# A change to a kernel

A Trainium2 kernel in Tile. Each change is traced through the code before it is run; then its result is given, and at the end why.

## The inputs

From the reference program:

~~~python
D_MODEL = 1024
BATCH = 1
SEQ = 1024
DEPTH = 1
N_MIXERS = 2
N_ATTN_LAYERS = (DEPTH + N_MIXERS - 1) // N_MIXERS
N_FOURIER_LAYERS = DEPTH // N_MIXERS
N_DIFF_HEADS = 8
DIFF_HEAD_DIM = D_MODEL // N_DIFF_HEADS // 2
DIFF_V_DIM = 2 * DIFF_HEAD_DIM
Q_BLOCK = 128
N_FOURIER_GROUPS = 4
FOURIER_GROUP_DIM = D_MODEL // N_FOURIER_GROUPS
N_EXPERT_GROUPS = 4
EXPERTS_PER_GROUP = 4
N_EXPERTS = N_EXPERT_GROUPS * EXPERTS_PER_GROUP
EXPERT_TOP_K = 2
D_EXPERT = D_MODEL // 2
N_ADA = 6
ADA_INIT_SCALE = 0.5
EPS = 1e-6
kernel_name = "hybrid_diffattn_fnet_hmoe_adaln"
_drawn_inputs = setup_inputs
def setup_inputs(seed: int = 0) -> dict:
    key = jax.random.key(seed)
    ks = jax.random.split(key, 24)
    D = D_MODEL
    def nrm(k, shape, scale):
        return jax.random.normal(k, shape, jnp.float32) * scale
    return {
        "x": nrm(ks[0], (BATCH, SEQ, D), 1.0),
        "c": nrm(ks[1], (BATCH, D), 1.0),
        "ada_w": nrm(ks[2], (DEPTH, D, N_ADA * D), ADA_INIT_SCALE * D ** -0.5),
        "ada_b": nrm(ks[3], (DEPTH, N_ADA * D), 0.02),
        "norm_mix": 1.0 + nrm(ks[4], (DEPTH, D), 0.02),
        "norm_ffn": 1.0 + nrm(ks[5], (DEPTH, D), 0.02),
        "attn_w_in": nrm(ks[6], (N_ATTN_LAYERS, D, 3 * D), D ** -0.5),
        "attn_lam_q1": nrm(ks[7], (N_ATTN_LAYERS, DIFF_HEAD_DIM), 0.1),
        "attn_lam_k1": nrm(ks[8], (N_ATTN_LAYERS, DIFF_HEAD_DIM), 0.1),
        "attn_lam_q2": nrm(ks[9], (N_ATTN_LAYERS, DIFF_HEAD_DIM), 0.1),
        "attn_lam_k2": nrm(ks[10], (N_ATTN_LAYERS, DIFF_HEAD_DIM), 0.1),
        "attn_subln": 1.0 + nrm(ks[11], (N_ATTN_LAYERS, DIFF_V_DIM), 0.02),
        "attn_w_out": nrm(ks[12], (N_ATTN_LAYERS, N_DIFF_HEADS * DIFF_V_DIM, D), (N_DIFF_HEADS * DIFF_V_DIM) ** -0.5),
        "fourier_w_in": nrm(ks[13], (N_FOURIER_LAYERS, D, D), D ** -0.5),
        "fourier_w_out": nrm(ks[14], (N_FOURIER_LAYERS, D, D), D ** -0.5),
        "router_group_w": nrm(ks[15], (DEPTH, D, N_EXPERT_GROUPS), D ** -0.5),
        "router_group_b": nrm(ks[16], (DEPTH, N_EXPERT_GROUPS), 0.01),
        "router_expert_w": nrm(ks[17], (DEPTH, D, N_EXPERT_GROUPS, EXPERTS_PER_GROUP), D ** -0.5),
        "router_expert_b": nrm(ks[18], (DEPTH, N_EXPERT_GROUPS, EXPERTS_PER_GROUP), 0.01),
        "expert_w_gate": nrm(ks[19], (DEPTH, N_EXPERTS, D, D_EXPERT), D ** -0.5),
        "expert_w_up": nrm(ks[20], (DEPTH, N_EXPERTS, D, D_EXPERT), D ** -0.5),
        "expert_w_down": nrm(ks[21], (DEPTH, N_EXPERTS, D_EXPERT, D), D_EXPERT ** -0.5),
        "norm_final": 1.0 + nrm(ks[22], (D,), 0.02),
    }
def setup_inputs(seed=0):
    import zlib
    import numpy as np
    out = dict(_drawn_inputs(seed))
    spreads = {}
    factors = {'norm_mix': 8.0,
     'norm_ffn': 5.288,
     'attn_lam_q1': 41.56,
     'attn_lam_k1': 60.744,
     'attn_lam_q2': 8.0,
     'attn_lam_k2': 8.0,
     'attn_subln': 7.882,
     'router_group_b': 8.0,
     'router_expert_b': 8.0,
     'norm_final': 8.038}
    for name, (base, spread) in spreads.items():
        noise = np.random.default_rng([zlib.crc32(name.encode()), seed]).standard_normal(out[name].shape)
        drawn = base * np.exp(spread * noise) if base else spread * noise
        out[name] = __import__('jax').numpy.asarray(drawn.astype(out[name].dtype))
    for name, factor in factors.items():
        out[name] = (out[name] * factor).astype(out[name].dtype)
    return out
~~~

## The kernel

This version passes the check below. Parts that the changes do not touch are left out, as marked.

~~~python
import concourse.bass as bass
import concourse.tile as tile
from concourse import mybir
F32 = mybir.dt.float32
F32R = mybir.dt.float32r
BF = mybir.dt.bfloat16
F16 = mybir.dt.float16
I32 = mybir.dt.int32
AF = mybir.ActivationFunctionType
OP = mybir.AluOpType
AX = mybir.AxisListType
PSUM = bass.MemoryType.PSUM
DRAM = bass.MemoryType.DRAM
P = 128
S = 1024
D = 1024
KT = D // P
TB = S // P
H = 8
DH = 64
G = 4
E = 4
NE = G * E
F = 512
EPS = 1e-6
LAM_INIT = 0.2
PAD_ROWS = P
def f(ap):
    return ap.bitcast(F32)
def build(tc, x, c, ada_w, ada_b, norm_mix, norm_ffn, w_in, lq1, lk1, lq2, lk2, subln, w_out,
# ... lines 31 to 37 left out
    def bcast(row):
        return row.to_broadcast([P, row.shape[-1]])
    const = tc.alloc_tile_pool(name="const", bufs=1)
    dram = tc.alloc_tile_pool(name="dram", bufs=1, space=DRAM)
    od = dram.tile([H, P, S], F32, name="od")
    h2d = dram.tile([S + PAD_ROWS, D], F32, name="h2d")
    accd = dram.tile([S + PAD_ROWS, D], F32, name="accd")
    modd = dram.tile([4, D], F32, name="modd")
# ... lines 46 to 48 left out
    ident = const.tile([P, P], F32, name="ident")
    ones = const.tile([P, P], F32, name="ones")
    onesm = const.tile([P, P], F32, name="onesm")
    epst = const.tile([P, 1], F32, name="epst")
    cols = const.tile([P, 40], F32, name="cols")
    scol = const.tile([P, KT], F32, name="scol")
    shcol = const.tile([P, KT], F32, name="shcol")
    gcol = const.tile([P, 1], F32, name="gcol")
    nlam = const.tile([P, 1], F32, name="nlam")
    L = const.tile([P, TB, 20], F32, name="L")
    hpool = tc.alloc_tile_pool(name="hT", bufs=1)
    hH = hpool.tile([P, KT, S], F32R, name="hH", tag="hH")
    hL = hpool.tile([P, KT, S], F32R, name="hL", tag="hL")
    wpool = tc.alloc_tile_pool(name="w", bufs=2)
    WB = 2
    negd_pool = tc.alloc_tile_pool(name="negd", bufs=1)
    negd = negd_pool.tile([P, 1920], F16, name="negd")
    ps = tc.alloc_tile_pool(name="ps", bufs=1, space=PSUM)
    st = tc.alloc_tile_pool(name="start", bufs=1)
    def ps_s():
        return ps.tile([P, S], F32, name="S", bufs=2)
    def ps_mm():
        return ps.tile([P, 512], F32, name="mm", bufs=2)
    def ps_tp():
        return ps.tile([P, 4, P], F32, name="tp")
    def ps_av():
        return ps.tile([P, 512], F32, name="av")
    LD = 16
    def ld_tile():
        return st.tile([P, D], F32, name="ld", bufs=LD)
    crow = st.tile([8, P], F32, name="crow")
    nc.sync.dma_start(crow, c.rearrange("b (k p) -> (b k) p", p=P))
    xb = []
    for t in range(TB):
        xt = ld_tile()
        nc.sync.dma_start(xt, x[t * P:(t + 1) * P])
        xb.append(xt)
    rows = st.tile([32, P], F32, name="rows")
# ... lines 87 to 89 left out
    NQ = 4
    QC = D // NQ
    KQ = KT // NQ
    adv = ada_w[:, 0:2 * D].rearrange("(k p) (j n) -> p k j n", p=P, j=2)
    aw = {}
    def load_aw(qt):
        for kh in range(0, KT, 2):
            a = ld_tile().rearrange("p (k j n) -> p k j n", k=2, j=2)
            for j in range(2):
                nc.sync.dma_start(a[:, :, j], adv[:, kh:kh + 2, j, qt * QC:(qt + 1) * QC])
            for i in range(2):
                aw[qt, kh + i] = a[:, i]
    Q, K, V = {}, {}, {}
    WS = {}
    def load_raw_w(h, m, raw=None):
        if raw is None:
            raw = wpool.tile([P, KT, P], F32, name="wraw", bufs=2)
        n0 = m * D + h * P
        nc.sync.dma_start(raw, w_in[:, :, n0:n0 + P])
        return raw
    def split_w(h, m, raw, pool=None, eng=nc.gpsimd):
        nb = 1 if pool else 2
        wh = (pool or wpool).tile([P, KT, P], F32R, name="wh", bufs=nb)
        wl = (pool or wpool).tile([P, KT, P], F32R, name="wl", bufs=nb)
        nc.scalar.copy(wh, raw)
        eng.tensor_tensor(wl, raw, f(wh), op=OP.subtract)
        WS[h, m] = (wh, wl)
    def load_split(h, m):
        split_w(h, m, load_raw_w(h, m))
# ... lines 119 to 121 left out
    idn = st.tile([P, P], F32, name="idn")
# ... lines 123 to 125 left out
    nc.vector.tensor_scalar(ident, idn, 0.0, None, op0=OP.is_equal)
    nc.gpsimd.memset(onesm, 1.0 / P)
    nc.gpsimd.iota(negd, pattern=[[-1, 1920]], base=896, channel_multiplier=1, allow_small_or_imprecise_dtypes=True)
    condc = const.tile([P, KT], F32, name="condc")
    cond = st.tile([P, KT], F32, name="cond")
# ... lines 131 to 134 left out
    xT = st.tile([P, KT, S], F32, name="xT")
    ss = st.tile([P, TB], F32, name="ss")
    rst = st.tile([P, TB], F32, name="rst")
    def square(t):
        nc.scalar.activation(ps_s(), xb[t], AF.Square, accum_out=ss[:, t:t + 1])
    def macc_step(qt, k):
        a = aw[qt, k]
        if k == 0:
            MA[qt] = st.tile([P, 2, QC], F32, name="macc", bufs=1)
            nc.vector.tensor_scalar(MA[qt], a, condc[:, 0:1], None, op0=OP.mult)
        else:
            nc.vector.scalar_tensor_tensor(MA[qt], a, condc[:, k:k + 1], MA[qt], op0=OP.mult, op1=OP.add)
    MA = {}
# ... lines 148 to 162 left out
        nc.scalar.activation(r, r, AF.Exp, scale=-0.5)
        nc.gpsimd.tensor_scalar(xb[t], xb[t], r, 1.0, op0=OP.mult, op1=OP.mult)
# ... lines 165 to 210 left out
    def chain_mm(pq, h, m, ch, k):
        wh, wl = WS[h, m]
        n = slice(ch * 512, (ch + 1) * 512)
        for i, (w, t) in enumerate(((wh, hH), (wh, hL), (wl, hH))):
            nc.tensor.matmul(pq, w[:, k], t[:, k, n], start=(k == 0 and i == 0), stop=(k == KT - 1 and i == 2))
            yield
    def quarter_chains(qt, ms, at=None):
        for k in range(qt * KQ, (qt + 1) * KQ):
            if at and k == qt * KQ + 1:
                at()
            for i in range(3):
                for m, ch in ms:
                    wh, wl = WS[0, m]
                    w, t = ((wh, hH), (wl, hH), (wh, hL))[i]
                    nc.tensor.matmul(chains[m, ch], w[:, k], t[:, k, ch * 512:(ch + 1) * 512],
                                     start=(k == 0 and i == 0), stop=(k == KT - 1 and i == 2))
# ... lines 227 to 240 left out
    lamv = st.tile([P, 4, DH], F32, name="lamv")
    for i, a in enumerate((lq1, lk1, lq2, lk2)):
        nc.sync.dma_start(lamv[:, i], bcast(a))
    lsum = st.tile([P, 2], F32, name="lsum")
    for i in range(2):
        lj = st.tile([P, DH], F32, name="lj")
# ... lines 247 to 251 left out
    zr = st.tile([P, 256], F32, name="zr")
# ... lines 253 to 257 left out
    at = tc.alloc_tile_pool(name="attn", bufs=1, reuse_waits="tile")
    at2 = tc.alloc_tile_pool(name="attn2", bufs=1, side="right", reuse_waits="tile")
    def evac_q(h, ch, pq):
        sc = DH ** -0.5 * 2.0 ** (h + 1)
        a = at.tile([P, 2, 512], F32R, name="Q", bufs=3)
        nc.scalar.activation(a[0:64, 0], pq[0:64], AF.Copy, scale=sc)
        nc.scalar.activation(a[64:128, 1], pq[64:128], AF.Copy, scale=sc)
        nc.vector.scalar_tensor_tensor(a[64:128, 0], pq[0:64], sc, f(a[0:64, 0]), op0=OP.mult, op1=OP.subtract)
        nc.vector.scalar_tensor_tensor(a[0:64, 1], pq[64:128], sc, f(a[64:128, 1]), op0=OP.mult, op1=OP.subtract)
        Q[h, ch] = a
    def evac_k(h, ch, pk):
        if ch == 0:
            K[h, 0] = at.tile([P, 3, S], F32R, name="K", bufs=2)
# ... lines 271 to 281 left out
    def evac_v(h, ch, pv):
        vt = at.tile([P, 512], F32, name="vt")
        nc.scalar.copy(vt, pv)
        return vt
    def finish_v(h, ch, vt):
        pt = ps_mm()
        for i in range(4):
            nc.tensor.transpose(pt[:, i * P:(i + 1) * P], vt[:, i * P:(i + 1) * P], ident)
            yield
        v = at.tile([P, 2, 512], F32R, name="V", bufs=4)
        nc.scalar.copy(v[:, 0], pt)
        nc.vector.tensor_tensor(v[:, 1], pt, f(v[:, 0]), op=OP.subtract)
        V[h, ch] = v
    def mm_gen(h, m, ch):
        pq = ps_mm()
        for k in range(KT):
            yield from chain_mm(pq, h, m, ch, k)
        return pq
# ... lines 300 to 325 left out
    def fill(n):
        while n > 0 and fill_q and fill_q[0][0] <= now[0]:
            try:
                next(fill_q[0][1])
                n -= 1
            except StopIteration:
                fill_q.pop(0)
    def until(d, key):
        while key not in d:
            fill(1)
    def qk(h, qb):
# ... lines 337 to 354 left out
        for m in range(2):
            e = at2.tile([P, S], F32, name="E", bufs=4)
            mn = at2.tile([P, 1], F32, name="mn", bufs=4)
# ... lines 358 to 360 left out
            sm = at2.tile([P, 1], F32, name="sm", bufs=4)
            nc.scalar.activation(e, e, AF.Exp, bias=mn, scale=-1.0, accum_out=sm)
            r = at2.tile([P, 1], F32, name="r", bufs=4)
# ... lines 364 to 366 left out
        r2 = at2.tile([P, 1], F32, name="r2", bufs=4)
# ... lines 368 to 371 left out
    AT = {}
    def tr(h, qb, a, kk):
        if qb % 2 == 0 and kk == 0:
            AT[h, qb // 2] = (at2.tile([P, KT, 256], F32R, name="aH", bufs=2),
                              at2.tile([P, KT, 256], F32R, name="aL", bufs=2))
        th, tl = AT[h, qb // 2]
        q = slice((qb % 2) * P, (qb % 2) * P + P)
        pt = ps_tp()
# ... lines 380 to 385 left out
    def av(h, qp):
# ... lines 387 to 397 left out
        sq = at2.tile([P, 256], F32, name="sq", bufs=2)
        nc.scalar.activation(sq, o, AF.Square)
        return h, qp, po, sq
    def av_norm(h, qp, po, sq):
        o = po[:, 0:256]
        ms = po[:, 256:512]
        nc.tensor.matmul(ms, onesm, sq, start=True, stop=True)
        nc.scalar.activation(sq, ms, AF.Ln, bias=epst)
        nc.scalar.activation(sq, sq, AF.Exp, scale=-0.5)
        on = at2.tile([P, 256], F32, name="on", bufs=2)
        nc.vector.scalar_tensor_tensor(on, o, gcol, sq, op0=OP.mult, op1=OP.mult)
        nc.sync.dma_start(od[h, :, qp * 256:(qp + 1) * 256], on)
    def mod_gen():
        for j in range(8):
            c0 = 2 * D + j * 512
            acc = at2.tile([P, 512], F32, name="macc2")
            aws = []
            for k in range(KT):
                a = at2.tile([P, 512], F32, name="aw2", bufs=2)
# ... lines 417 to 422 left out
            bb = at2.tile([1, 512], F32, name="bb", tag="aw2", bufs=2)
# ... lines 424 to 428 left out
    A = {}
# ... lines 430 to 446 left out
    def post_consts():
        cst = at.tile([P, 3, D], F32, name="K", bufs=2)
        g1b, sh2b, s2b = (cst[:, i] for i in range(3))
        nfb = at.tile([P, D], F32, name="V", bufs=4)
        nc.sync.dma_start(g1b, bcast(modd[0:1]))
        nc.sync.dma_start(sh2b, bcast(modd[1:2]))
        nc.sync.dma_start(s2b, bcast(modd[2:3]))
        nc.sync.dma_start(nfb, bcast(norm_ffn))
        nc.vector.scalar_tensor_tensor(s2b, s2b, 1.0, nfb, op0=OP.add, op1=OP.mult)
        return g1b, sh2b, s2b
    def router_bias():
        srow = at2.tile([8, P], F32, name="srow", tag="on", bufs=2)
        nc.sync.dma_start(srow, modd[1:2].rearrange("b (k p) -> (b k) p", p=P))
        pt = ps_tp().rearrange("p a b -> p (a b)")
        nc.tensor.transpose(pt[:, 0:8], srow, ident[0:8, 0:8])
        shc = at2.tile([P, KT], F32, name="shc", tag="sq", bufs=2)
        nc.vector.tensor_copy(shc, pt[:, 0:8])
        sw = at2.tile([P, KT, 20], F32, name="sw", tag="on", bufs=2)
# ... lines 465 to 469 left out
    WO = []
    def load_wo(h):
        if not WO:
            WO.append(hpool.tile([P, H, D], F32R, name="woH", tag="hH"))
            WO.append(hpool.tile([P, H, D], F32R, name="woL", tag="hL"))
        wr = wpool.tile([P, D], F32, name="wraw", bufs=2)
        nc.sync.dma_start(wr, w_out[:, h])
        nc.scalar.copy(WO[0][:, h], wr)
        nc.gpsimd.tensor_tensor(WO[1][:, h], wr, f(WO[0][:, h]), op=OP.subtract)
    def post_gen(cst):
        g1b, sh2b, s2b = cst
        st = {}
        def load(t):
            tk = slice(t * P, (t + 1) * P)
            orw = wpool.tile([P, H, P], F32, name="wraw", bufs=2)
            nc.sync.dma_start(orw, od.rearrange("h p t -> p h t")[:, :, tk])
            oH = wpool.tile([P, H, P], F32R, name="wh", bufs=2)
            oL = wpool.tile([P, H, P], F32R, name="wl", bufs=2)
            nc.scalar.copy(oH, orw)
            nc.vector.tensor_tensor(oL, orw, f(oH), op=OP.subtract)
            st[t] = [oH, oL]
        def chunk(t, n):
# ... lines 492 to 505 left out
            else:
                nc.scalar.activation(rst, sq[:, 1:2], AF.Ln, scale=1.0 / D, bias=sq[:, 0:1])
                nc.scalar.activation(rst, rst, AF.Exp, scale=-0.5)
                nc.sync.dma_start(accd[t * P:(t + 1) * P], xt)
        def trans(t, kk, pt=None):
            a = st[t][2]
            if kk == 0:
                st[t].append(at.tile([P, KT, P], F32, name="Q", bufs=3))
            h2T = st[t][6]
            if pt is None:
                pt = ps_tp() if kk == 0 else ps_av().rearrange("p (a b) -> p a b", b=P)
            for i in range(4):
                k = kk * 4 + i
                nc.tensor.transpose(pt[:, i], a[:, k * P:(k + 1) * P], ident)
                yield
            nc.scalar.copy(h2T[:, kk * 4:kk * 4 + 4], pt)
        def write_h2(t):
            a, rst = st[t][2], st[t][5]
            nc.vector.scalar_tensor_tensor(a, a, rst, sh2b, op0=OP.mult, op1=OP.add)
            nc.sync.dma_start(h2d[t * P:(t + 1) * P], a)
        def router(t, ks, pl):
            h2T = st[t][6]
            for k in ks:
                nc.tensor.matmul(pl, h2T[:, k], wr20[:, k], start=(k == 0), stop=(k == KT - 1))
                yield
            if k == KT - 1:
                nc.vector.scalar_tensor_tensor(L[:, t], pl, st[t][5], br20, op0=OP.mult, op1=OP.add)
        def pl_tp():
            return ps_tp().rearrange("p a b -> p (a b)")[:, 0:20]
        load(0)
        for t in range(TB):
            if t + 1 < TB:
                while now[0] < 7 * 8 + 2 * ((t + 1) // 2) + 4 and now[0] < 64:
                    yield
                load(t + 1)
            tg, nb = ("V", 4) if t % 2 else ("Q", 3)
            xt = at.tile([P, D], F32, name="xt", tag="V", bufs=4)
            nc.sync.dma_start(xt, x[t * P:(t + 1) * P])
            st[t] += [at.tile([P, D], F32, name="hrow", tag=tg, bufs=nb), xt,
                      const.tile([P, 2], F32, name="s2", bufs=2), const.tile([P, 1], F32, name="r2", bufs=2)]
# ... lines 546 to 571 left out
        a = st[t][2]
        nc.scalar.activation(a, a, AF.Copy, scale=st[t][5])
        nc.gpsimd.tensor_tensor(a, a, sh2b, op=OP.add)
        nc.sync.dma_start(h2d[t * P:(t + 1) * P], a)
        last_order.__exit__(None, None, None)
    wr20 = const.tile([P, KT, 20], F32, name="wr20")
    nc.sync.dma_start(wr20[:, :, 0:4], rgw[0].rearrange("(k p) g -> p k g", p=P))
    nc.sync.dma_start(wr20[:, :, 4:20], rew[0].rearrange("(k p) g e -> p k (g e)", p=P))
    br20 = const.tile([P, 20], F32, name="br20")
# ... lines 581 to 588 left out
    for i, (h, qb) in enumerate(seq):
        now[0] = i
        if h == H - 1 and qb == 2:
            until(Q, (h, 1))
        if h == H - 1 and qb in (2, 3):
            for j in range(4):
                load_wo((qb - 2) * 4 + j)
# ... lines 596 to 612 left out
        if i >= 2:
            for _ in range(2 if i % 4 == 0 else 1):
                next(mods, None)
        if qb % 2 == 1:
            pend = (h, qb // 2)
    WP = {}
    NP = 12
    NSLOT = 16
    HP = 100
    NRAW = 8
    NEARLY = 3
    CNT = 62
    PRV = (90, 96, 102, 100, 106, 200, 201, 201)
    PRV2 = (90, 96, 102, 200, 200, 201, 201, 201)
    FIN = (-1, 92, 201)
    SPL = (0, 0, 0, 0, 40, 50, 60, 70, 80, 90, 100, 110)
    RAW = {}
    def load_raw(e, i):
        raw = mwr.tile([P, 1024], F32, name="wraw", bufs=NRAW)
        if i < 8:
            src = (wg if i % 2 == 0 else wu)[0, e].rearrange("(k p) n -> p k n", p=P)
            hf, kk = i // 4, (i // 2) % 2
            nc.sync.dma_start(raw.rearrange("p (k n) -> p k n", k=4),
                              src[:, kk * 4:kk * 4 + 4, hf * 256:hf * 256 + 256])
        else:
            nc.sync.dma_start(raw, wd[0, e, (i - 8) * P:(i - 7) * P])
        RAW[e, i] = raw
    nslot = [0]
    def slot_tiles():
        pool, nb = (mwr, NEARLY) if nslot[0] % NSLOT < NEARLY else (mw, NSLOT - NEARLY)
        nslot[0] += 1
        return [pool.tile([P, 1024], F32R, name=n, bufs=nb) for n in ("whi", "wlo")]
    def split_hi(e, i):
        high, low = slot_tiles()
        nc.scalar.copy(high, RAW[e, i])
        WP[e, i] = (high, low)
    def split_lo(e, i, eng=None):
        high, low = WP[e, i]
        eng = eng or (nc.gpsimd if i in ((6, 7) if e == NE - 1 else (2, 3)) else nc.vector)
        eng.tensor_tensor(low, RAW.pop((e, i)), f(high), op=OP.subtract)
    def split_piece(e, i):
        split_hi(e, i)
        split_lo(e, i)
    nraw, nsplit = [0], [0]
    def raw_to(n):
        while nraw[0] < min(n, NE * NP):
            load_raw(*divmod(nraw[0], NP))
            nraw[0] += 1
    def split_to(n):
        while nsplit[0] < min(n, NE * NP):
            split_piece(*divmod(nsplit[0], NP))
            nsplit[0] += 1
            raw_to(nsplit[0] + NRAW)
# ... lines 666 to 671 left out
    mwr = tc.alloc_tile_pool(name="moewr", bufs=1, side="right", reuse_waits="tile")
# ... lines 673 to 684 left out
    mp = tc.alloc_tile_pool(name="moe", bufs=1, reuse_waits="tile")
    mps = tc.alloc_tile_pool(name="moep", bufs=1, space=PSUM, reuse_waits="tile")
    mw = tc.alloc_tile_pool(name="moew", bufs=1, reuse_waits="tile")
    iop = mp.tile([P, P], F32, name="iop", tag="xa")
    nc.gpsimd.iota(iop, pattern=[[1, P]], base=0, channel_multiplier=-1, allow_small_or_imprecise_dtypes=True)
    scr2 = mp.tile([P, D], F32, name="scr2", tag="xb")
    ut = scr2[:, 256:320].bitcast(BF)
# ... lines 692 to 694 left out
    io1 = mp.tile([P, 2 * P], BF, name="io1")
    nc.gpsimd.iota(io1, pattern=[[1, 2 * P]], base=1, channel_multiplier=0, allow_small_or_imprecise_dtypes=True)
    pri = mp.tile([P, 4], F32, name="pri")
    nc.gpsimd.iota(pri, pattern=[[-1, 4]], base=4, channel_multiplier=0, allow_small_or_imprecise_dtypes=True)
    pj = mp.tile([P, 1], F32, name="pj")
    nc.gpsimd.iota(pj, pattern=[[0, 1]], base=S, channel_multiplier=1, allow_small_or_imprecise_dtypes=True)
    njn = mp.tile([P, 1], F32, name="njn")
    nc.gpsimd.iota(njn, pattern=[[0, 1]], base=0, channel_multiplier=-1, allow_small_or_imprecise_dtypes=True)
    g2b = mp.tile([P, D], F32, name="g2b")
    nc.scalar.dma_start(g2b, bcast(modd[3:4]))
    mhalf = mp.tile([P, 1], F32, name="mhalf")
    nc.gpsimd.memset(mhalf, -0.5)
    v = nc.vector
    scr = mp.tile([P, D], F32, name="scr", tag="yo")
    used = [0]
    def rtile(n, *shape, dt=F32):
        m = 1
        for d in shape:
            m *= d
        w = m if dt == F32 else m // 2
        a = scr[:, used[0]:used[0] + w]
        used[0] += w
# ... lines 717 to 719 left out
        if len(shape) == 1:
            return a
        names = ["d%d" % i for i in range(len(shape))]
        return a.rearrange("p (%s) -> p %s" % (" ".join(names), " ".join(names)),
                           **{k: d for k, d in zip(names[1:], shape[1:])})
    prib = pri[:, None, :].to_broadcast([P, TB, 4])
    def first_max(name, src, mx):
        v.tensor_reduce(mx, src, axis=AX.X, op=OP.max)
        o = rtile(name, TB, 4)
        wm = rtile(name + "w", TB)
        v.tensor_tensor(o, src, mx[:, :, None].to_broadcast([P, TB, 4]), op=OP.is_equal)
        yield o
        v.tensor_tensor(o, o, prib, op=OP.mult)
        v.tensor_reduce(wm, o, axis=AX.X, op=OP.max)
        yield
        v.tensor_tensor(o, o, wm[:, :, None].to_broadcast([P, TB, 4]), op=OP.is_equal)
        yield
    aux = mp.tile([P, TB, NE, 6], BF, name="aux")
    ti = scr2[:, 0:P].rearrange("p (t e) -> p t e", t=TB)
    nc.gpsimd.iota(ti, pattern=[[0, TB], [0, NE]], base=0, channel_multiplier=1,
                   allow_small_or_imprecise_dtypes=True)
    nc.gpsimd.tensor_copy(aux[:, :, :, 0], ti)
    ti2 = scr2[:, P:2 * P].rearrange("p (t e) -> p t e", t=TB)
    nc.gpsimd.iota(ti2, pattern=[[P, TB], [0, NE]], base=-S, channel_multiplier=0,
                   allow_small_or_imprecise_dtypes=True)
    nc.gpsimd.tensor_copy(aux[:, :, :, 1], ti2)
    nc.gpsimd.memset(aux[:, :, :, 2], 1.0)
    moe_order = tc.manual_schedule(engines={mybir.EngineType.Activation, mybir.EngineType.DVE,
                                            mybir.EngineType.Pool})
# ... lines 749 to 754 left out
    ge = rtile("ge", TB, 4)
    v.tensor_tensor(ge, gl, gmax[:, :, None].to_broadcast([P, TB, 4]), op=OP.subtract)
    nc.scalar.activation(ge, ge, AF.Exp)
    next(fm)
# ... lines 759 to 763 left out
    es = rtile("es", TB, E)
    v.tensor_reduce(es, t16.rearrange("p t g e -> p t e g"), axis=AX.X, op=OP.add)
    v.tensor_reduce(gw, ge, axis=AX.X, op=OP.add)
    fm = first_max("o1", es, m1)
    o1 = next(fm)
# ... lines 769 to 771 left out
    lim = rtile("lim", TB, E)
    v.tensor_scalar(lim, o1, 0.5, -3.0e38, op0=OP.subtract, op1=OP.mult)
    v.tensor_tensor(es, es, lim, op=OP.min)
    fm = first_max("o2", es, m2)
    o2 = next(fm)
    v.tensor_tensor(d2, m2, m1, op=OP.subtract)
    nc.scalar.activation(d2, d2, AF.Exp)
    next(fm)
# ... lines 780 to 783 left out
    v.tensor_scalar(w1, d2, 1.0, None, op0=OP.add)
    mkb = rtile("mkb", TB, NE, dt=BF)
    v.tensor_tensor(mkb.rearrange("p t (g e) -> p t g e", g=G), oGb, t4[:, :, None, :].to_broadcast([P, TB, G, E]),
                    op=OP.mult)
    ppos = mps.tile([P, TB, NE], F32, name="idx")
    nc.tensor.matmul(ppos, ut, mkb, start=True, stop=False)
    for t in range(TB - 1):
        nc.tensor.matmul(ppos[:, t + 1:], ob, mkb[:, t:t + 1].to_broadcast([P, TB - 1 - t, NE]),
                         start=False, stop=(t == TB - 2))
    v.reciprocal(w1, w1)
    v.tensor_tensor(w1, w1, gw, op=OP.mult)
    v.tensor_tensor(d2, d2, w1, op=OP.mult)
    pos1 = mp.tile([P, TB, NE], F32, name="pos1")
    v.scalar_tensor_tensor(pos1, ppos, 1.0, mkb, op0=OP.add, op1=OP.mult)
    pcnt = mps.tile([P, NE], F32, name="idx")
    for t in range(TB):
        nc.tensor.matmul(pcnt, ob, mkb[:, t], start=(t == 0), stop=(t == TB - 1))
    cnt = mp.tile([P, NE], I32, name="cnt")
    gates = rtile("gates", TB, G, E)
    gr = gates.rearrange("p t g e -> p t (g e)")
    def gate_parts():
        ew = rtile("ew", TB, E)
        v.tensor_tensor(ew, o1, w1[:, :, None].to_broadcast([P, TB, E]), op=OP.mult)
        v.tensor_tensor(t4, o2, d2[:, :, None].to_broadcast([P, TB, E]), op=OP.mult)
        v.tensor_tensor(ew, ew, t4, op=OP.add)
        v.tensor_tensor(gates, oGb, ew[:, :, None, :].to_broadcast([P, TB, G, E]), op=OP.mult)
        for i in range(3):
            v.tensor_copy(aux[:, :, :, 3 + i], gr)
            if i < 2:
                v.tensor_tensor(gr, gr, aux[:, :, :, 3 + i], op=OP.subtract)
    def slots(e, nb, base=None, eng=nc.gpsimd):
        n = nb * P
        if base is None:
            oh = mp.tile([P, TB, n], BF, name="oh")
        else:
            oh = mp.tile([P, TB, n], BF, name="ohl", tag="hid", bufs=2)
        if base is None:
            for t in range(TB):
                eng.tensor_scalar(oh[:, t, :n], io1[:, :n], pos1[:, t, e:e + 1], None, op0=OP.is_equal)
        else:
            for t in range(TB):
                v.tensor_scalar(oh[:, t, :n], io1[:, :n], base, pos1[:, t, e:e + 1], op0=OP.add, op1=OP.is_equal)
        return oh
    def slots_mm(e, nb, oh):
        pi = mps.tile([P, 2, 6], F32, name="idx")
        for b in range(nb):
            for t in range(TB):
                nc.tensor.matmul(pi[:, b], oh[:, t, b * P:(b + 1) * P], aux[:, t, e], start=(t == 0), stop=(t == TB - 1))
        ax = mp.tile([P, 2, 6], F32, name="ax", bufs=2)
        v.tensor_copy(ax[:, :nb], pi[:, :nb])
        tt = mp.tile([P, 2, 4], F32, name="tt", bufs=4)
        idx = mp.tile([P, 2], I32, name="ix", bufs=4)
        v.tensor_scalar(tt[:, :nb, 0], ax[:, :nb, 2], njn, pj, op0=OP.mult, op1=OP.add)
        v.tensor_tensor(tt[:, :nb, 1], ax[:, :nb, 0], ax[:, :nb, 1], op=OP.add)
        v.tensor_tensor(idx[:, :nb], tt[:, :nb, 0], tt[:, :nb, 1], op=OP.add)
        v.tensor_tensor(tt[:, :nb, 2], ax[:, :nb, 3], ax[:, :nb, 4], op=OP.add)
        v.tensor_tensor(tt[:, :nb, 3], tt[:, :nb, 2], ax[:, :nb, 5], op=OP.add)
        return idx, tt
    def gather(idx, b, tag):
        xg = mp.tile([P, D], F32, name="xg" + tag, tag=tag)
        nc.gpsimd.indirect_dma_start(out=xg, out_offset=None, in_=h2d,
                                     in_offset=bass.IndirectOffsetOnAxis(ap=idx[:, b:b + 1], axis=0))
        return xg
    def xpose(xg, XT=None):
        if XT is None:
            XT = mp.tile([P, 2, KT, P], F32R, name="XT", bufs=2)
        for kk in range(2):
            pt = mps.tile([P, 4, P], F32, name="xt", bufs=2)
            for i in range(4):
                k = kk * 4 + i
                nc.tensor.transpose(pt[:, i], xg[:, k * P:(k + 1) * P], ident)
                yield
            r = slice(kk * 4, kk * 4 + 4)
            with tc.high_priority(offset=HP):
                nc.scalar.copy(XT[:, 0, r], pt)
                v.tensor_tensor(XT[:, 1, r], pt, f(XT[:, 0, r]), op=OP.subtract)
        return XT
    def run(g):
        try:
            while True:
                next(g)
        except StopIteration as r:
            return r.value
    PB = []
    nfin, yo14, ix14, ss14, jk = [None], [None], [None], [None], [None]
    def acc_rows(e, ix):
        xc = PB[3] if e == NE - 2 else mp.tile([P, D], F32, name="xc", tag="xa")
        nc.gpsimd.indirect_dma_start(out=xc, out_offset=None, in_=accd,
                                     in_offset=bass.IndirectOffsetOnAxis(ap=ix, axis=0))
        return xc
    def out_rows(ix, o):
        nc.gpsimd.indirect_dma_start(out=out, out_offset=bass.IndirectOffsetOnAxis(ap=ix, axis=0),
                                     in_=o, in_offset=None, bounds_check=S - 1, oob_is_err=False)
    def rstd_of(ss):
        nc.gpsimd.tensor_scalar(ss[:, 0:1], ss[:, 0:1], 1.0 / D, EPS, op0=OP.mult, op1=OP.add)
        nc.gpsimd.tensor_tensor(ss[:, 1:2], ss[:, 0:1], mhalf, op=OP.pow)
        return ss[:, 1:2]
    def ss_tile():
        return mp.tile([P, 2], F32, name="ss", bufs=8)
    def finish14(step=None):
        xc, yo = PB[3], yo14[0]
        if step in (0, None):
            nc.gpsimd.tensor_tensor(xc, xc, yo, op=OP.add)
        if step in (1, None):
            ss14[0] = ss_tile()
            nc.scalar.activation(yo, xc, AF.Square, accum_out=ss14[0][:, 0:1])
            rstd_of(ss14[0])
        if step in (2, None):
            v.scalar_tensor_tensor(xc, xc, ss14[0][:, 1:2], nfin[0], op0=OP.mult, op1=OP.mult)
            out_rows(ix14[0], xc)
    def finish15(ix, py, yo, xc):
        sq = ss_tile()
        for i in range(2):
            h = slice(i * 512, (i + 1) * 512)
            v.tensor_tensor(yo[:, h], py[i], g2b[:, h], op=OP.mult)
            v.tensor_tensor(xc[:, h], xc[:, h], yo[:, h], op=OP.add)
            nc.scalar.activation(py[i], xc[:, h], AF.Square, accum_out=sq[:, i:i + 1])
            if i == 0:
                nc.scalar.activation(sq[:, 0:1], sq[:, 0:1], AF.Identity, scale=1.0 / D, bias=epst)
        v.tensor_tensor(yo, xc, nfin[0], op=OP.mult)
        r = sq[:, 1:2]
        nc.scalar.activation(r, r, AF.Ln, scale=1.0 / D, bias=sq[:, 0:1])
        nc.scalar.activation(r, r, AF.Exp, scale=-0.5)
        nc.scalar.activation(yo[:, 0:512], yo[:, 0:512], AF.Copy, scale=r)
        v.tensor_scalar(yo[:, 512:1024], yo[:, 512:1024], r, None, op0=OP.mult)
        out_rows(ix, yo)
    def norm_load(t, p):
        nc.sync.dma_start(p, accd[t * P:(t + 1) * P])
    def norm_sum(t, p):
        SS[t] = ss_tile()
        nc.scalar.activation(jk[0], p, AF.Square, accum_out=SS[t][:, 0:1])
        rstd_of(SS[t])
    def norm_store(t, p):
        v.scalar_tensor_tensor(p, p, SS[t][:, 1:2], nfin[0], op0=OP.mult, op1=OP.mult)
        nc.sync.dma_start(out[t * P:(t + 1) * P], p)
    SS = {}
    def block(e, XT, idx, tt, b, hooks=()):
        hooks = list(hooks)
        count = [0]
        ix = idx[:, b:b + 1]
        xc = []
        if e >= NE - 2:
            hooks = sorted(hooks + [(62, lambda: xc.append(acc_rows(e, ix)))], key=lambda hk: hk[0])
        py = [mps.tile([P, 512], F32, name="py%d" % i) for i in range(2)]
        def step():
            while hooks and hooks[0][0] <= count[0]:
                hooks.pop(0)[1]()
            count[0] += 1
        def gu(hf):
            pg = mps.tile([P, 2, 256], F32, name="gu", bufs=2)
            for k in range(KT):
                for xi, wi in ((0, 0), (0, 1), (1, 0)):
                    for i in range(2):
                        step()
                        nc.tensor.matmul(pg[:, i], XT[:, xi, k], WP[e, hf * 4 + (k // 4) * 2 + i][wi].rearrange("p (k n) -> p k n", k=4)[:, k % 4],
                                         start=(k == 0 and xi == 0 and wi == 0 and i == 0),
                                         stop=(k == KT - 1 and xi == 1 and i == 1), skip_group_check=True)
                        yield
            sl = mp.tile([P, 256], F32, name="sl")
            with tc.high_priority(offset=HP):
                nc.scalar.activation(sl, pg[:, 0], AF.Silu)
                v.scalar_tensor_tensor(sl, sl, tt[:, b, 3:4], pg[:, 1], op0=OP.mult, op1=OP.mult)
            return sl
        def hid(sl):
            ph = mps.tile([P, 2, P], F32, name="tp")
            for i in range(2):
                nc.tensor.transpose(ph[:, i], sl[:, i * P:(i + 1) * P], ident)
            hT = mp.tile([P, 2, 2, P], F32R, name="hid", bufs=2)
            with tc.high_priority(offset=HP):
                nc.scalar.copy(hT[:, 0], ph)
                v.tensor_tensor(hT[:, 1], ph, f(hT[:, 0]), op=OP.subtract)
            return hT
        def down(hf, hT):
            for n in range(2):
                ns = slice(n * 512, (n + 1) * 512)
                for i in range(2):
                    for xi, wi in ((0, 0), (0, 1), (1, 0)):
                        step()
                        nc.tensor.matmul(py[n], hT[:, xi, i], WP[e, 8 + hf * 2 + i][wi][:, ns],
                                         start=(hf == 0 and i == 0 and xi == 0 and wi == 0),
                                         stop=(hf == 1 and i == 1 and xi == 1), skip_group_check=True)
        s0 = run(gu(0))
        g1 = gu(1)
        for _ in range(20):
            next(g1)
        h0 = hid(s0)
        s1 = run(g1)
        down(0, h0)
        h1 = hid(s1)
        if e == NE - 1:
            nc.scalar.preload_act_table_set("natural_log_exp_and_others")
        for count[0] in (200, 201):
            step()
        down(1, h1)
        yo = yo14[0] if e == NE - 2 else mp.tile([P, D], F32, name="yo")
        if e == NE - 1:
            finish15(ix, py, yo, xc[0])
            return
        v.tensor_tensor(yo[:, 0:512], py[0], g2b[:, 0:512], op=OP.mult)
        nc.scalar.copy(yo[:, 512:1024], py[1])
        nc.gpsimd.tensor_tensor(yo[:, 512:1024], yo[:, 512:1024], g2b[:, 512:1024], op=OP.mult)
        nc.gpsimd.indirect_dma_start(out=accd, out_offset=bass.IndirectOffsetOnAxis(ap=ix, axis=0),
                                     in_=yo, in_offset=None, compute_op=OP.add)
        if e == NE - 2:
            nc.gpsimd.tensor_copy(ix14[0], ix)
    oh = slots(0, 2, eng=v)
    v.tensor_copy(cnt, pcnt)
    gate_parts()
    ns = {0: slots_mm(0, 2, oh)}
    XG = {(0, 0): gather(ns[0][0], 0, "xa"), (0, 1): gather(ns[0][0], 1, "xb")}
    oh = slots(1, 2, eng=v)
    for i in range(NEARLY, NRAW):
        split_hi(0, i)
# ... lines 997 to 1000 left out
    XT = run(xpose(XG[0, 0]))
    ns[1] = slots_mm(1, 2, oh)
    XG[1, 0] = gather(ns[1][0], 0, "xa")
    split_to(NP)
    bs = mp.tile([P, 1], F32, name="bs")
    cnts = {}
    for e in range(NE):
        idx, tt = ns[e]
        def load_cnt(e=e):
            cnts[e] = nc.values_load(cnt[0:1, e:e + 1], min_val=0, max_val=S)
        hooks = [(CNT, load_cnt)]
        if e + 1 < NE:
            xp = [None]
            def xpose_half(e=e, xp=xp):
                if xp[0] is None:
                    xp[0] = xpose(XG[e + 1, 0])
                    for _ in range(4):
                        next(xp[0])
                else:
                    xp[0] = run(xp[0])
            hooks += [(90, xpose_half), (200, xpose_half)]
        if e + 2 < NE:
            oh = slots(e + 2, 2)
            def smm(e=e, oh=oh):
                ns[e + 2] = slots_mm(e + 2, 2, oh)
            def gat(e=e):
                XG[e + 2, 0] = gather(ns[e + 2][0], 0, "xa")
            hooks += [(107, smm), (201, gat)]
        s0 = nsplit[0]
        for j in range(NP):
            n = NP * e + NSLOT - NP + j + 1
            if e == NE - 2 and n > NP * (e + 1) + 2:
                continue
            hooks.append((SPL[j], lambda n=n: split_to(n)))
        if e == NE - 2:
            nfin[0] = mp.tile([P, D], F32, name="nfin", tag="oh")
            nc.sync.dma_start(nfin[0], bcast(norm_final.rearrange("(b n) -> b n", b=1)))
            yo14[0] = jk[0] = mp.tile([P, D], F32, name="yo14", tag="yo")
            ix14[0] = mp.tile([P, 1], I32, name="ix14")
            def loads():
                PB.extend(f(a) for _ in range(2) for a in slot_tiles())
                for t in range(3):
                    norm_load(t, PB[t])
            hooks.append((51, loads))
            for t in range(3):
                hooks.append((PRV[t], lambda t=t: norm_sum(t, PB[t])))
                hooks.append((PRV[t], lambda t=t: norm_store(t, PB[t])))
        if e == NE - 1:
            def loads():
                for t in range(3):
                    norm_load(3 + t, PB[t])
                for t in range(2):
                    PB.append(mwr.tile([P, D], F32, name="wraw", bufs=NRAW))
                    norm_load(6 + t, PB[4 + t])
                jk[0] = mwr.tile([P, D], F32, name="wraw", bufs=NRAW)
            hooks.append((48, loads))
            for i in range(3):
                hooks.append((FIN[i], lambda i=i: finish14(i)))
            for t in range(3, TB):
                hooks.append((PRV[t], lambda t=t: norm_sum(t, PB[t - 3 if t < 6 else t - 2])))
                hooks.append((PRV2[t], lambda t=t: norm_store(t, PB[t - 3 if t < 6 else t - 2])))
        hooks.sort(key=lambda hk: hk[0])
        block(e, XT, idx, tt, 0, hooks)
        n = cnts[e]
        tc.no_sync_barrier()
        with tc.If(n > P):
            block(e, run(xpose(XG[e, 1], XT)), idx, tt, 1, [(20, finish14)] if e == NE - 2 else ())
            tc.no_sync_barrier()
            with tc.If(n > 2 * P):
                v.memset(bs, float(2 * P))
                with tc.For_i(2 * P, n, P):
                    ix, tx = slots_mm(e, 1, slots(e, 1, base=bs))
                    xc = gather(ix, 0, "xa" if e == NE - 2 else "yo")
                    block(e, run(xpose(xc, XT)), ix, tx, 0, [(20, finish14)] if e == NE - 2 else ())
                    v.tensor_scalar(bs, bs, float(P), None, op0=OP.add)
        if e + 1 < NE:
            XG[e + 1, 1] = gather(ns[e + 1][0], 1, "xb")
            XT = xp[0]
    moe_order.__exit__(None, None, None)
    mw.release()
    mwr.release()
    mps.release()
    mp.release()
    pe_order.__exit__(None, None, None)
    dram.release()
    const.release()
_INS = ["x", "c", "ada_w", "ada_b", "norm_mix", "norm_ffn", "attn_w_in", "attn_lam_q1", "attn_lam_k1",
        "attn_lam_q2", "attn_lam_k2", "attn_subln", "attn_w_out", "router_group_w", "router_group_b",
        "router_expert_w", "router_expert_b", "expert_w_gate", "expert_w_up", "expert_w_down", "norm_final"]
def kernel(**inputs):
    import numpy as np
    import concourse.bacc as bacc
    from concourse.bass_utils import run_bass_kernel_spmd
    nc = bacc.Bacc("TRN2", target_bir_lowering=False, num_devices=1)
    arrays, args = {}, []
    for name in _INS:
        a = np.ascontiguousarray(inputs[name])
        arrays["in_" + name] = a
        args.append(nc.dram_tensor("in_" + name, a.shape, mybir.dt.from_np(a.dtype), kind="ExternalInput").ap())
    o = nc.dram_tensor("out_0", (1, S, D), F32, kind="ExternalOutput").ap()
    with tile.TileContext(nc) as tc:
        build(tc, *args, o)
    r = run_bass_kernel_spmd(nc, [arrays], core_ids=[0])
    return r.results[0]["out_0"]
~~~

## The check

Each version is built for the chip and then run in the instruction-level simulator with its race detector on. The run must end, and the outputs must be finite and agree with the reference within bounds. A version can fail by a data race, a semaphore race, a deadlock, NaN or inf, wrong values, a read of memory that it has not written, or a refusal by the build. The simulator fills memory that was never written with NaN and refuses most reads of bytes that still belong to an earlier tile. Tile gives a tile its slot at its first write; tiles of one tag take their slots in the order in which the code first writes them, while other ready work may be reordered; a deadlock over slots is found when the kernel is built.

## Change 1, to the kernel above

~~~diff
--- before.py
+++ after.py
@@ -622,6 +622,7 @@
     NRAW = 8
     NEARLY = 3
     CNT = 62
+    M2 = 64
     PRV = (90, 96, 102, 100, 106, 200, 201, 201)
     PRV2 = (90, 96, 102, 200, 200, 201, 201, 201)
     FIN = (-1, 92, 201)
@@ -812,7 +813,7 @@
             if i < 2:
                 v.tensor_tensor(gr, gr, aux[:, :, :, 3 + i], op=OP.subtract)
     def slots(e, nb, base=None, eng=nc.gpsimd):
-        n = nb * P
+        n = P + M2 if nb == 2 else P
         if base is None:
             oh = mp.tile([P, TB, n], BF, name="oh")
         else:
@@ -827,10 +828,14 @@
     def slots_mm(e, nb, oh):
         pi = mps.tile([P, 2, 6], F32, name="idx")
         for b in range(nb):
+            m = M2 if b else P
             for t in range(TB):
-                nc.tensor.matmul(pi[:, b], oh[:, t, b * P:(b + 1) * P], aux[:, t, e], start=(t == 0), stop=(t == TB - 1))
+                nc.tensor.matmul(pi[:m, b], oh[:, t, b * P:b * P + m], aux[:, t, e], start=(t == 0), stop=(t == TB - 1))
         ax = mp.tile([P, 2, 6], F32, name="ax", bufs=2)
-        v.tensor_copy(ax[:, :nb], pi[:, :nb])
+        if nb == 2:
+            nc.gpsimd.memset(ax[M2:, 1], 0.0)
+            v.tensor_copy(ax[:M2, 1], pi[:M2, 1])
+        v.tensor_copy(ax[:, 0], pi[:, 0])
         tt = mp.tile([P, 2, 4], F32, name="tt", bufs=4)
         idx = mp.tile([P, 2], I32, name="ix", bufs=4)
         v.tensor_scalar(tt[:, :nb, 0], ax[:, :nb, 2], njn, pj, op0=OP.mult, op1=OP.add)
@@ -841,8 +846,9 @@
         return idx, tt
     def gather(idx, b, tag):
         xg = mp.tile([P, D], F32, name="xg" + tag, tag=tag)
-        nc.gpsimd.indirect_dma_start(out=xg, out_offset=None, in_=h2d,
-                                     in_offset=bass.IndirectOffsetOnAxis(ap=idx[:, b:b + 1], axis=0))
+        m = M2 if b else P
+        nc.gpsimd.indirect_dma_start(out=xg[:m], out_offset=None, in_=h2d,
+                                     in_offset=bass.IndirectOffsetOnAxis(ap=idx[:m, b:b + 1], axis=0))
         return xg
     def xpose(xg, XT=None):
         if XT is None:
@@ -857,6 +863,13 @@
             with tc.high_priority(offset=HP):
                 nc.scalar.copy(XT[:, 0, r], pt)
                 v.tensor_tensor(XT[:, 1, r], pt, f(XT[:, 0, r]), op=OP.subtract)
+        return XT
+    def xpose_small(xg, XT):
+        pt = mps.tile([P, KT, M2], F32, name="xt", bufs=2)
+        for k in range(KT):
+            nc.tensor.transpose(pt[:, k], xg[:M2, k * P:(k + 1) * P], ident[:M2, :M2])
+        nc.scalar.copy(XT[:, 0, :, 0:M2], pt)
+        v.tensor_tensor(XT[:, 0, :, M2:], pt, f(XT[:, 0, :, 0:M2]), op=OP.subtract)
         return XT
     def run(g):
         try:
@@ -891,16 +904,23 @@
         if step in (2, None):
             v.scalar_tensor_tensor(xc, xc, ss14[0][:, 1:2], nfin[0], op0=OP.mult, op1=OP.mult)
             out_rows(ix14[0], xc)
-    def finish15(ix, py, yo, xc):
+    def finish15(ix, py, yo, xc, small):
         sq = ss_tile()
+        if small:
+            yo, xc, py, sq = yo[:M2], xc[:M2], [a[:M2] for a in py], sq[:M2]
+        nf = nfin[0][:M2] if small else nfin[0]
+        ep = epst[:M2] if small else epst
         for i in range(2):
             h = slice(i * 512, (i + 1) * 512)
-            v.tensor_tensor(yo[:, h], py[i], g2b[:, h], op=OP.mult)
+            if small:
+                v.tensor_tensor(yo[:, h], yo[:, h], g2b[:M2, h], op=OP.mult)
+            else:
+                v.tensor_tensor(yo[:, h], py[i], g2b[:, h], op=OP.mult)
             v.tensor_tensor(xc[:, h], xc[:, h], yo[:, h], op=OP.add)
             nc.scalar.activation(py[i], xc[:, h], AF.Square, accum_out=sq[:, i:i + 1])
             if i == 0:
-                nc.scalar.activation(sq[:, 0:1], sq[:, 0:1], AF.Identity, scale=1.0 / D, bias=epst)
-        v.tensor_tensor(yo, xc, nfin[0], op=OP.mult)
+                nc.scalar.activation(sq[:, 0:1], sq[:, 0:1], AF.Identity, scale=1.0 / D, bias=ep)
+        v.tensor_tensor(yo, xc, nf, op=OP.mult)
         r = sq[:, 1:2]
         nc.scalar.activation(r, r, AF.Ln, scale=1.0 / D, bias=sq[:, 0:1])
         nc.scalar.activation(r, r, AF.Exp, scale=-0.5)
@@ -917,10 +937,13 @@
         v.scalar_tensor_tensor(p, p, SS[t][:, 1:2], nfin[0], op0=OP.mult, op1=OP.mult)
         nc.sync.dma_start(out[t * P:(t + 1) * P], p)
     SS = {}
-    def block(e, XT, idx, tt, b, hooks=()):
+    def block(e, XT, idx, tt, b, hooks=(), small=None):
         hooks = list(hooks)
         count = [0]
         ix = idx[:, b:b + 1]
+        xs, small = small, small is not None
+        R = M2 if small else P
+        terms = ((0, 0), (0, 1)) if small else ((0, 0), (0, 1), (1, 0))
         xc = []
         if e >= NE - 2:
             hooks = sorted(hooks + [(62, lambda: xc.append(acc_rows(e, ix)))], key=lambda hk: hk[0])
@@ -932,36 +955,42 @@
         def gu(hf):
             pg = mps.tile([P, 2, 256], F32, name="gu", bufs=2)
             for k in range(KT):
-                for xi, wi in ((0, 0), (0, 1), (1, 0)):
+                for xi, wi in terms:
                     for i in range(2):
                         step()
                         nc.tensor.matmul(pg[:, i], XT[:, xi, k], WP[e, hf * 4 + (k // 4) * 2 + i][wi].rearrange("p (k n) -> p k n", k=4)[:, k % 4],
                                          start=(k == 0 and xi == 0 and wi == 0 and i == 0),
-                                         stop=(k == KT - 1 and xi == 1 and i == 1), skip_group_check=True)
+                                         stop=(k == KT - 1 and (xi, wi) == terms[-1] and i == 1), skip_group_check=True)
                         yield
             sl = mp.tile([P, 256], F32, name="sl")
+            if small:
+                lo = xs[:R, hf * 512:(hf + 1) * 512].rearrange("p (i n) -> p i n", i=2)
+                nc.scalar.copy(lo, pg[R:])
+                v.tensor_tensor(lo, lo, pg[:R], op=OP.add)
+                pg = lo
             with tc.high_priority(offset=HP):
-                nc.scalar.activation(sl, pg[:, 0], AF.Silu)
-                v.scalar_tensor_tensor(sl, sl, tt[:, b, 3:4], pg[:, 1], op0=OP.mult, op1=OP.mult)
+                nc.scalar.activation(sl[:R], pg[:R, 0], AF.Silu)
+                v.scalar_tensor_tensor(sl[:R], sl[:R], tt[:R, b, 3:4], pg[:R, 1], op0=OP.mult, op1=OP.mult)
             return sl
         def hid(sl):
             ph = mps.tile([P, 2, P], F32, name="tp")
             for i in range(2):
-                nc.tensor.transpose(ph[:, i], sl[:, i * P:(i + 1) * P], ident)
+                nc.tensor.transpose(ph[:, i, :R], sl[:R, i * P:(i + 1) * P], ident[:R, :R])
             hT = mp.tile([P, 2, 2, P], F32R, name="hid", bufs=2)
+            hi, lo = (hT[:, 0, :, :R], hT[:, 0, :, R:]) if small else (hT[:, 0], hT[:, 1])
             with tc.high_priority(offset=HP):
-                nc.scalar.copy(hT[:, 0], ph)
-                v.tensor_tensor(hT[:, 1], ph, f(hT[:, 0]), op=OP.subtract)
+                nc.scalar.copy(hi, ph[:, :, :R])
+                v.tensor_tensor(lo, ph[:, :, :R], f(hi), op=OP.subtract)
             return hT
         def down(hf, hT):
             for n in range(2):
                 ns = slice(n * 512, (n + 1) * 512)
                 for i in range(2):
-                    for xi, wi in ((0, 0), (0, 1), (1, 0)):
+                    for xi, wi in terms:
                         step()
                         nc.tensor.matmul(py[n], hT[:, xi, i], WP[e, 8 + hf * 2 + i][wi][:, ns],
                                          start=(hf == 0 and i == 0 and xi == 0 and wi == 0),
-                                         stop=(hf == 1 and i == 1 and xi == 1), skip_group_check=True)
+                                         stop=(hf == 1 and i == 1 and (xi, wi) == terms[-1]), skip_group_check=True)
         s0 = run(gu(0))
         g1 = gu(1)
         for _ in range(20):
@@ -976,14 +1005,22 @@
             step()
         down(1, h1)
         yo = yo14[0] if e == NE - 2 else mp.tile([P, D], F32, name="yo")
+        if small:
+            for n in range(2):
+                ns = slice(n * 512, (n + 1) * 512)
+                nc.scalar.copy(yo[:R, ns], py[n][R:])
+                v.tensor_tensor(yo[:R, ns], yo[:R, ns], py[n][:R], op=OP.add)
         if e == NE - 1:
-            finish15(ix, py, yo, xc[0])
+            finish15(ix[:R], py, yo, xc[0], small)
             return
-        v.tensor_tensor(yo[:, 0:512], py[0], g2b[:, 0:512], op=OP.mult)
-        nc.scalar.copy(yo[:, 512:1024], py[1])
-        nc.gpsimd.tensor_tensor(yo[:, 512:1024], yo[:, 512:1024], g2b[:, 512:1024], op=OP.mult)
-        nc.gpsimd.indirect_dma_start(out=accd, out_offset=bass.IndirectOffsetOnAxis(ap=ix, axis=0),
-                                     in_=yo, in_offset=None, compute_op=OP.add)
+        if small:
+            nc.gpsimd.tensor_tensor(yo[:R], yo[:R], g2b[:R], op=OP.mult)
+        else:
+            v.tensor_tensor(yo[:, 0:512], py[0], g2b[:, 0:512], op=OP.mult)
+            nc.scalar.copy(yo[:, 512:1024], py[1])
+            nc.gpsimd.tensor_tensor(yo[:, 512:1024], yo[:, 512:1024], g2b[:, 512:1024], op=OP.mult)
+        nc.gpsimd.indirect_dma_start(out=accd, out_offset=bass.IndirectOffsetOnAxis(ap=ix[:R], axis=0),
+                                     in_=yo[:R], in_offset=None, compute_op=OP.add)
         if e == NE - 2:
             nc.gpsimd.tensor_copy(ix14[0], ix)
     oh = slots(0, 2, eng=v)
@@ -1064,11 +1101,11 @@
         n = cnts[e]
         tc.no_sync_barrier()
         with tc.If(n > P):
-            block(e, run(xpose(XG[e, 1], XT)), idx, tt, 1, [(20, finish14)] if e == NE - 2 else ())
+            block(e, xpose_small(XG[e, 1], XT), idx, tt, 1, [(20, finish14)] if e == NE - 2 else (), XG[e, 1])
             tc.no_sync_barrier()
-            with tc.If(n > 2 * P):
-                v.memset(bs, float(2 * P))
-                with tc.For_i(2 * P, n, P):
+            with tc.If(n > P + M2):
+                v.memset(bs, float(P + M2))
+                with tc.For_i(P + M2, n, P):
                     ix, tx = slots_mm(e, 1, slots(e, 1, base=bs))
                     xc = gather(ix, 0, "xa" if e == NE - 2 else "yo")
                     block(e, run(xpose(xc, XT)), ix, tx, 0, [(20, finish14)] if e == NE - 2 else ())
~~~

### Trace

1. Hunks in order.
 - `M2 = 64`: a new constant.
 - `slots`: `n` becomes 192 for `nb == 2` and 128 otherwise; touches tags "oh" and "hid".
 - `slots_mm`: the second group writes `pi[:64, 1]`; `ax` is filled by a Pool memset and two DVE copies.
 - `gather`: 64 rows for `b` = 1, tag "xb".
 - `xpose_small`: one PSUM tile of tag "xt"; writes `XT[:, 0]`, hi in columns 0:64 and lo in 64:128.
 - `finish15`: 64-row views.
 - `block`: `xs`, `R`, `terms`; scratch in `xs`; changes to `sl`, `ph`, `hT`, `py`, `yo`.
 - Tail of `block`: 64-row scatter and multiply.
 - Main loop: small second block; overflow from 192.

2. Slot numbering. `pos1` is 1-based. Block 0 takes 1..128, block 1 takes `io1[:, 128:192]` = 129..192, and the loop has `bs` = 192, so 193..320 on its first trip. `For_i(P + M2, n, P)` with n = 200 runs once at 192; with n = 330 it runs at 192 and 320, where `bs` is 320. No token is dropped or taken twice. The "oh" tile is 8·192·2 = 3072 bytes, and `nfin` with tag "oh" is 4096, so the slot does not grow. "ohl" stays 8·128·2 = 2048, equal to `hid` at 2·2·128·4.

3. `slots_mm`. Are `ax` rows 64..127 of column 1 written before `v.tensor_scalar(tt[:, :nb, 0], ax[:, :nb, 2], njn, pj, ...)`? `nc.gpsimd.memset(ax[M2:, 1], 0.0)` writes them, in SBUF and at partition 64; Tile orders Pool before DVE. Values: 0·njn + pj = S + p, plus 0, gives idx 1088..1151, inside the S + 128 rows. Weight column 3 sums to 0. `pi[64:, 1]` is never read. The second group's start clears the bank's bits for the quadrants it writes, but group 0 has already ended, so no later add is lost. With `nb` = 1 only `ax[:, 0]` is written and only `:1` is read. Closed.

4. Could the memset stall Pool for ever? `ax` has 2 buffers. The third slot waits for the DVE readers of the first `ax`, which come before in the code order and need their matmuls and Pool's own earlier memset of that `ax`. Pool's earlier work (`slots` for that expert) is already in front of it. There is no cycle.

5. `gather`. `xg[:64]` is filled and rows 64..127 of "xb" stay unwritten. Readers of `XG[e, 1]`: `xg[:M2, ...]` in `xpose_small` and `xs[:R, ...]` in `gu`. Neither goes past row 63. The full `xpose` is used only on `XG[.., 0]` and on `xc` gathered with `b` = 0, all 128 rows.

6. `xpose_small`. `pt` is 8·64·4 = 2048 bytes, exactly one bank. Each transpose has input [64, 128], identity [64, 64] and output [128, 64]: consistent. The hi copy fills `XT[:, 0, :, 0:64]`, and lo = pt − hi fills 64:128, both with F32R outputs. DVE has one PSUM input. ACT's read and DVE's read of the bank are ordered by the dependence on hi. The previous block's matmuls read `XT` first; Tile holds the overwrite. It is a plain function, called without `run`, and returns `XT`.

7. `gu`. The stationary operand `XT[:, 0, k]` has 128 columns, so output rows 0:64 are hi·W and 64:128 are lo·W. `terms` (0,0),(0,1) add W hi and W lo, so the sum of the two halves is the full product, lo·lo included. Start is set once, at the first matmul; `pg[:, 1]` finds clear bits and overwrites, as `skip_group_check` intends. Stop falls at k = 7, (0,1), i = 1. For the full block `terms[-1]` is (1,0), which agrees with the old `xi == 1`.

8. Does the scratch hurt? `lo` is `xs[:64, 0:512]` for hf 0 and 512:1024 for hf 1, viewed [64, 2, 256]. All eight transposes read `xs` before `gu` is traced, so the write waits for them. `nc.scalar.copy(lo, pg[R:])` goes from partitions 64..127 to 0..63, an operand start of 64 on one side; `evac_q` in the passing code shifts the same way on DVE, from `pq[0:64]` to `a[64:128, 0]`. For ACT, an engine with separate input and output patterns, the Trainium skill gives no bar: it says only that partitions come from dim 0 of each operand. A little doubt stays. The add has one SBUF and one PSUM input. After `pg = lo`, Silu and the multiply take 64-row views, `tt[:R, b, 3:4]` included.

9. `hid` and `down`. `ph[:, i, :64]` comes from `sl[:64]` with a 64×64 identity. hi and lo fill `hT[:, 0, :, 0:64]` and `64:128`, so all 128 columns of `hT[:, 0, i]` are written; `hT[:, 1]` is not, and `terms` never has xi = 1. Rows 64.. of `sl` and columns 64.. of `ph` are not read.

10. Hook counts. A small `gu` has 8·2·2 = 32 steps; 20 calls of `next(g1)` fit in it. The count passes 62 in the second `gu` (64 in all), so `acc_rows` runs; `finish14` at 20 runs before it, so `PB[3]` is free when regathered. "gu" has two buffers and `pg` of half 0 is evacuated independently of half 1.

11. Output side. `yo[:64, ns]` is copy of `py[n][64:]` plus `py[n][:64]`; both halves were written by 128-column matmuls. The scatter takes `ix[:64]` and `yo[:64]`, with unique rows. For e = 14, `yo14` rows 64.. still hold the squares from `finish14`, written and finite; the later `finish14` sends them with idx ≥ 1088, which `bounds_check=S - 1` skips. For e = 15, `finish15` slices `yo`, `xc`, `py`, `sq`, `nf` and `ep` alike to 64 rows, multiplies the already summed `yo` by `g2b`, and `out_rows(ix, yo)` takes 64 of each. The non-small call has `ix[:128]`, unchanged.

12. Pad rows of `accd`: `acc_rows` still gathers all 128 rows of `ix`, at the same addresses as the old code when slots are unused. What fills the pad rows first is in omitted lines; the change adds no new address. It removes only some adds onto them.

13. Weighing. Arithmetic, coverage, slots and hooks all close. The riskiest new access is the ACT copy from PSUM partitions 64..127 to partitions 0..63 of `xs`, together with reusing `xs` as scratch; the former has legal 64-row operands, and the latter is closed by the transposes of `xg[:M2, ...]` preceding it and by the next "xb" gather coming after the If. The forecast is a pass; if anything fails, a build rule on a shifted or partial operand is the likeliest.

Verdict before the run: it passes the check (chance of passing: 86 in 100).

### Result

The version passed the check.

## Why change 1 passed

A near version deadlocked:

~~~text
DeadlockException: Deadlock detected!
Tile lo_7631 (needed by I-7632, InstTensorCopy from kernel.py::967) is waiting for a slot of tag 'xb' of pool 'moe' (bufs=1); all of that tag's slots are held by xgxb_7224.
If the tiles on a line above must be live at the same time, raise bufs= for their tag or give some of them another tag.
  line 1137, in kernel: with tile.TileContext(nc) as tc:
~~~

From that version to this one:

~~~diff
--- before.py
+++ after.py
@@ -938,8 +938,9 @@
         nc.sync.dma_start(out[t * P:(t + 1) * P], p)
     SS = {}
-    def block(e, XT, idx, tt, b, hooks=(), small=False):
+    def block(e, XT, idx, tt, b, hooks=(), small=None):
         hooks = list(hooks)
         count = [0]
         ix = idx[:, b:b + 1]
+        xs, small = small, small is not None
         R = M2 if small else P
         terms = ((0, 0), (0, 1)) if small else ((0, 0), (0, 1), (1, 0))
@@ -964,7 +965,7 @@
             sl = mp.tile([P, 256], F32, name="sl")
             if small:
-                lo = mp.tile([P, 2, 256], F32, name="lo", tag="xb")
-                nc.scalar.copy(lo[:R], pg[R:])
-                v.tensor_tensor(lo[:R], lo[:R], pg[:R], op=OP.add)
+                lo = xs[:R, hf * 512:(hf + 1) * 512].rearrange("p (i n) -> p i n", i=2)
+                nc.scalar.copy(lo, pg[R:])
+                v.tensor_tensor(lo, lo, pg[:R], op=OP.add)
                 pg = lo
             with tc.high_priority(offset=HP):
@@ -1101,5 +1102,5 @@
         tc.no_sync_barrier()
         with tc.If(n > P):
-            block(e, xpose_small(XG[e, 1], XT), idx, tt, 1, [(20, finish14)] if e == NE - 2 else (), True)
+            block(e, xpose_small(XG[e, 1], XT), idx, tt, 1, [(20, finish14)] if e == NE - 2 else (), XG[e, 1])
             tc.no_sync_barrier()
             with tc.If(n > P + M2):
~~~

The place most easily broken is the 64-row scratch `lo` in `gu`, used to add the two halves of `pg`. In the near version it was `lo = mp.tile([P, 2, 256], F32, name="lo", tag="xb")`. The message says that `lo_7631` waited for a slot of tag 'xb' (`bufs=1`), all held by `xgxb_7224`. That holder is a tile which `gather(..., 1, "xb")` makes outside `with tc.If(n > P)`, and `xpose_small` reads it only inside the If. The message does not say why its slot was not given back; likely a tile written outside an If and read inside it is released only after the If, which Tile schedules as one unit, so a second 'xb' tile inside cannot get the slot.

The passing version asks for no slot: `lo = xs[:R, hf * 512:(hf + 1) * 512]...` is a view of the gathered tile, passed in as `XG[e, 1]`.

Reusing those bytes is sound. All eight transposes in `xpose_small` read `xg[:M2, ...]` before `gu` writes there, the two `hf` calls use disjoint columns, and `gather(ns[e + 1][0], 1, "xb")` is traced after the If. The deciding fact, that the only slot of tag 'xb' was still held by the gathered tile, comes from the message.

The trace in hindsight. The forecast was right. Step 8 decided it: `lo` is a view of `xs`, written after the transposes that read it. The trace did not say that the view avoids asking for a second 'xb' slot inside the If, which is what the near version's message turns on.

Step 12 is false in "It removes only some adds onto them": at n = 200 the overflow loop now runs once with 8 used slots and 120 unused ones, which add onto pad rows 8 to 127, where the old second block added onto 72 to 127 only.

The pass settles step 8's doubt about the ACT copy from `pg[R:]` for the build and simulator; a chip run is not run. Step 12 also rested on left-out lines for who fills the pad rows.

To carry over. When scratch is added inside a `tc.If`, check whether its tag's only slot is held by a tile made outside and read inside; a view of that tile, written after its last reader, needs no slot.
